# A change to a kernel

A Trainium2 kernel in raw Bass. Each change is traced through the code before it is run; then its result is given, and at the end why.

## The inputs

From the reference program:

~~~python
D_MODEL = 1024
BATCH = 1
SEQ = 256
DEPTH = 1
DEC_BATCH = 8
DEC_SEQ = 4
PAST_LEN = 1024
PAGE_SIZE = 128
ATT_HEAD_DIM = 64
ATT_WIDTH = D_MODEL // 2
ATT_HEADS = ATT_WIDTH // ATT_HEAD_DIM
DILATIONS = ((128, 1), (512, 4), (2048, 16))
MAX_WINDOW = 2048
ATT_BLOCK = 128
ROPE_DIM = ATT_HEAD_DIM // 4
ROPE_THETA = 500000.0
SSM_HEAD_DIM = 64
SSM_WIDTH = D_MODEL - ATT_WIDTH
SSM_HEADS = SSM_WIDTH // SSM_HEAD_DIM
SSM_GROUPS = 2
SSM_STATE = 128
CONV_WIDTH = 4
CONV_CH = SSM_WIDTH + 2 * SSM_GROUPS * SSM_STATE
SSM_CHUNK = 128
MIX_WIDTH = ATT_WIDTH + SSM_WIDTH
IN_WIDTH = 3 * ATT_WIDTH + SSM_WIDTH + SSM_HEADS + CONV_CH
N_MEM = 256
MEM_HEADS = 4
MEM_HEAD_DIM = 128
MEM_WIDTH = MEM_HEADS * MEM_HEAD_DIM
N_EXPERTS = 32
TOP_K = 4
D_FF = D_MODEL
SWIGLU_LIMIT = 7.0
SWIGLU_ALPHA = 1.702
MOE_BLOCK = 128
NORM_EPS = 1e-6
kernel_name = 'hymba_dilated_ssd_moe_decode_step'
~~~

The reference program's inputs, by name, type and shape:

~~~text
x_prompt: float32 [1, 256, 1024]
x_sample: float32 [8, 4, 1024]
cache_win_k: float32 [1, 8, 1024, 8, 64]
cache_win_v: float32 [1, 8, 1024, 8, 64]
state_conv: float32 [1, 8, 3, 1024]
state_ssm: float32 [1, 8, 8, 64, 128]
cache_mem_k: float32 [1, 8, 256, 4, 128]
cache_mem_v: float32 [1, 8, 256, 4, 128]
mem_prompt: float32 [1, 256, 1024]
norm_mix: float32 [1, 1024]
w_in: float32 [1, 1024, 3080]
q_gain: float32 [1, 64]
k_gain: float32 [1, 64]
conv_w: float32 [1, 4, 1024]
conv_b: float32 [1, 1024]
dt_bias: float32 [1, 8]
a_log: float32 [1, 8]
d_skip: float32 [1, 8]
ssm_out_gain: float32 [1, 512]
w_out: float32 [1, 1024, 1024]
norm_mem: float32 [1, 1024]
mem_in_gain: float32 [1, 1024]
w_mem_q: float32 [1, 1024, 512]
w_mem_k: float32 [1, 1024, 512]
w_mem_v: float32 [1, 1024, 512]
mem_q_gain: float32 [1, 128]
mem_k_gain: float32 [1, 128]
w_mem_o: float32 [1, 512, 1024]
norm_ffn: float32 [1, 1024]
w_router: float32 [1, 1024, 32]
b_router: float32 [1, 32]
w_gate_up: float32 [1, 32, 1024, 2048]
b_gate_up: float32 [1, 32, 2048]
w_down: float32 [1, 32, 1024, 1024]
b_down: float32 [1, 32, 1024]
~~~

## The kernel

This version passes the check below. Parts that the changes do not touch are left out, as marked.

~~~python
from contextlib import ExitStack
import concourse.bass as bass
import concourse.mybir as mybir
import numpy as np
F32 = mybir.dt.float32
I32 = mybir.dt.int32
U32 = mybir.dt.uint32
ALU = mybir.AluOpType
ACT = mybir.ActivationFunctionType
AX = mybir.AxisListType
P = 128
D = 1024
KT = D // P
SEQ = 256
NB = 8
NS = 4
NTS = NB * NS
PAST = 1024
NTOK = SEQ + NTS
ROWS = [P, P, NTS]
COL0 = [0, P, 2 * P]
AH, DH = 8, 64
SH, NST = 8, 128
MH, MD, NM = 4, 128, 256
NE, FF = 32, 1024
TOPK = 4
EPS = 1e-6
SLOTS = 64
NPASS_MAX = -(-NTOK // SLOTS)
INW = 3080
NEG = -1.0e30
ROPE_HALF = 8
UNIT = 4096
RING = 6
UNITS = (["q", "k", "v", "z", "xbc0", "xbc1", "h0", "scratch"]
# ... lines 36 to 38 left out
U = {n: i for i, n in enumerate(UNITS)}
def slot_loads(upto, slot):
    return sum({"s": 0, "p": 0, "K": 2, "V": 2, "m": 2}.get(UNITS[i][0], 1) for i in range(slot, upto, RING))
def constants():
# ... lines 43 to 60 left out
    ang_s = (PAST + np.tile(np.arange(NS), 2 * NB)).astype(f)[:, None] * inv[None, :]
# ... lines 62 to 64 left out
    def count(dist):
        return sum(((dist >= 0) & (dist % d == 0) & (dist <= w)).astype(f)
                   for w, d in ((128, 1), (512, 4), (2048, 16)))
    def log_count(n, scale):
        return np.where(n > 0, np.log(np.maximum(n, 1)) / scale, NEG).astype(f)
# ... lines 70 to 74 left out
    step = row % NS
# ... lines 76 to 79 left out
        nk = np.arange(NTS)
# ... lines 81 to 87 left out
def packed_constants():
    at, cols, parts = {}, 0, []
    for n, a in constants().items():
        r, w = a.shape
        at[n] = (r, cols, w)
        full = np.zeros((P, w), np.float32)
        full[:r] = a
        parts.append(full)
        cols += w
    return at, np.concatenate(parts, 1)
ROWP = [("q_gain", DH), ("k_gain", DH), ("dt_bias", SH), ("a_log", SH), ("d_skip", SH), ("mem_q_gain", MD),
        ("mem_k_gain", MD), ("b_router", NE), ("norm_ffn", D)]
COLP = [("norm_mix", 8), ("norm_mem", 8), ("mem_in_gain", 8), ("norm_ffn_c", 8), ("ssm_out_gain", 4),
        ("conv_b", 8), ("conv_w", 32), ("qk_gain_s", DH)]
def offsets(pairs):
    at, c = {}, 0
    for n, w in pairs:
        at[n] = (c, w)
        c += w
    return at, c
def build(nc, a, o, until=99):
    const_at, const_np = packed_constants()
    NC = const_np.shape[1]
    row_at, NR = offsets(ROWP)
    col_at, NCP = offsets(COLP)
    with ExitStack() as ctx:
        def sb(name, shape, dt=F32):
            return ctx.enter_context(nc.sbuf_tensor(name, shape, dt))
        sems = {}
        def sem(name):
            if name not in sems:
                sems[name] = ctx.enter_context(nc.semaphore(name))
            return sems[name]
        ring = sb("ring", [P, RING, UNIT])
        X = sb("X", [P, 3, D])
        CN = sb("CN", [P, NC])
        RP = sb("RP", [P, NR])
        CP = sb("CP", [P, NCP])
        mixT = sb("mixT", [P, 8, NTOK])
        WDT = sb("WDT", [P, KT, SH])
        WR = sb("WR", [P, KT, NE])
# ... lines 129 to 131 left out
        AR = 18800
        arena = sb("arena", [P, AR])
        PS = ctx.enter_context(nc.psum_tensor("PS", [P, 8, 512], F32))
        def cst(n):
            r, c, w = const_at[n]
            return CN[0:r, c:c + w]
        def rowp(n, rows=P):
            c, w = row_at[n]
            return RP[0:rows, c:c + w]
        def colp(n):
            c, w = col_at[n]
            return CP[:, c:c + w]
        def ar(at, *dims):
            n = int(np.prod(dims))
            assert at + n <= AR, (at, dims)
            v = arena[:, at:at + n]
            if len(dims) == 1:
                return v
            names = "abcde"[:len(dims)]
            return v.rearrange("p (" + " ".join(names) + ") -> p " + " ".join(names),
                               **{names[i]: dims[i] for i in range(len(dims))})
        def sm(at, *dims):
            n = int(np.prod(dims))
            assert at + n <= 512
            v = small[:, at:at + n]
            if len(dims) == 1:
                return v
            names = "abcde"[:len(dims)]
            return v.rearrange("p (" + " ".join(names) + ") -> p " + " ".join(names),
                               **{names[i]: dims[i] for i in range(len(dims))})
        def slot(name, *dims):
            v = ring[:, (U[name] if isinstance(name, str) else name) % RING, 0:int(np.prod(dims))]
            if len(dims) == 1:
                return v
            names = "abcde"[:len(dims)]
            return v.rearrange("p (" + " ".join(names) + ") -> p " + " ".join(names),
                               **{names[i]: dims[i] for i in range(len(dims))})
        ident = cst("ident")
        XN = ar(0, 3, D)
        hT = ar(3072, KT, NTOK)
        QK = ar(5376, 2, 2, AH, DH)
        QKS = ar(7424, AH, DH)
        V = ar(7936, 3, AH * DH)
        Z = ar(9472, 3, 512)
        XP = ar(11008, 8, 3 + SEQ)
        XS = ar(13080, 8, NB, 3 + NS)
        QSC = ar(13528, 2 * AH, DH)
        CVS = ar(14552, 8, NTS)
        TAIL = ar(14808, 8, 27)
        CONVO = ar(15024, D)
        UT = ar(16496, 8, NTOK)
        SC = ar(17000, D)
        QB = ar(0, 4, NB, NTS)
# ... lines 185 to 187 left out
        SCO = [ar(5376, 8, P), ar(3200, 8, SEQ)]
        PT = ar(13528, 2, 8, P)
        XB = ar(11008, 3, 768)
        XD = ar(1152, 3, 512)
        XDE = ar(2688, 3, 512)
        HT0 = ar(4224, 512)
        CM = ar(4736, 2, NB, NTS)
        SEG = ar(5376, SH, P)
        DTRI = ar(6400, SH, P)
        DREP = ar(6912, SH, DH)
        STM = ar(7424, 2, P)
        Y = ar(13528, 3, 512)
        HOUT = ar(15064, 4, NST)
        YSQ = ar(15576, 512)
        BNM = ar(16496, 2, NB, P)
        KTB = ar(1152, 2, 4, 5 * P)
        SS = ar(6272, 5 * P + NTS)
        PTS = ar(6944, 6, P)
        HMT = ar(5376, KT, NM)
        MK = ar(7424, 2, MH, MD)
        MV = ar(8448, 2, MH * MD)
        MKT = ar(9472, MH, NM)
        MQ = ar(10496, 3, MH, MD)
        QMT = ar(12032, MH, NTOK)
        QMB = ar(13184, MH, NB, 32)
        SMM = ar(14208, MH, NM)
        MOM = ar(14208, MH * MD)
        PTM = ar(15232, 2, MH, P)
        KTM = ar(16256, 2, MH, NM)
        MP = ar(16256, 2, D)
        SS2 = ar(10496, NM)
        OT = mixT[:, 0:MH, :]
        BGU = ar(5376, 2 * FF)
        BD = ar(7424, D)
        XG = ar(13736, 512)
        XT = ar(8448, KT, SLOTS)
        AT = ar(8960, 4, P)
        YB = ar(9472, 512)
        LP = ar(14640, NTOK)
        LAST_BANKS = ((6, 7), (2, 3), (4, 5))
        SW = ar(14248, 3 * P)
        SEL = ar(10272, 3, SLOTS)
        SELW = ar(10464, 3, 2, SLOTS)
        G1 = ar(10848, 2, SLOTS * 4)
        SG = ar(11360, 2, SLOTS * 4)
        U1 = ar(11872, 2, SLOTS * 4)
        AC = ar(12384, 512)
        EROW = ar(12896, SLOTS)
        POSM = ar(12960, NE + 1, 3)
        GW = ar(13060, NE + 1, 3)
        MSK = ar(13160, 3, NE)
        LG = ar(13256, 3, NE)
        OH4 = ar(13352, 3, TOPK, NE)
        CUM = 256
        SSQ = sm(0, 3)
        RS = sm(3, 3)
        SSH = sm(8, 48)
        DTR = sm(56, 3, SH)
        DTA = sm(80, 3, SH)
        DTV = sm(104, 3, SH)
        ACU = sm(128, 3, SH)
        EAC = sm(152, 3, SH)
        TOE = sm(176, 3, SH)
        DT1 = sm(200, 3, SH)
        AEX = sm(224, SH)
        DEC1 = sm(232, SH)
        DECS = sm(240, 4, NB)
        MX = sm(272, 3, 8)
        NMX = sm(296, 3, 8)
        DEN = sm(320, 3, 8)
        RDEN = sm(344, 3, 8)
        TOPV = sm(368, 3, 8)
        TOPF = sm(392, 3, 8)
        TOPW = sm(416, 3, TOPK)
        CNT = sm(428, 4)
        NPF = sm(432, 1)
        TS = sm(436, 8)
        HD = sm(444, 8)
        block = ctx.enter_context(nc.Block())
        @block.tensor
        def _(pe):
            mm = nc.tensor.matmul
            def transpose_rows(src, tiles, n0, free=None):
                for t in tiles:
                    pe.wait_ge(sem("rows_normed"), n0 + t + 1)
                    n = ROWS[t]
                    for k in range(KT):
                        bank, col = (2 * t + k // 4, k % 4 * P) if t < 2 else (4, k * n)
                        last = nc.tensor.transpose(PS[:, bank, col:col + n], src[0:n, t, k * P:(k + 1) * P],
                                                   ident[0:n, 0:n])
                    last.then_inc(sem("rows_turned"), 1)
            def loaded(name):
                u = U[name]
                pe.wait_ge(sem(f"slot{u % RING}_loaded"), 16 * slot_loads(u + 1, u % RING))
# ... lines 282 to 378 left out
            def turn_probs(i, banks):
                pe.wait_ge(sem("probs_ready"), i + 1)
                for j in range(i + 1):
                    for s in range(8):
                        last = nc.tensor.transpose(PS[:, banks[2 * j + s // 4], s % 4 * P:(s % 4 + 1) * P],
                                                   SCO[i][:, s, j * P:(j + 1) * P], ident)
                last.then_inc(sem("probs_turned"), 1)
            def weigh_values(i, bank):
                pe.wait_ge(sem("probs_kept"), i + 1)
                for s in range(8):
                    b, c = s // 2, s % 2
                    p, e = 2 * (b // 2) + c, b % 2
                    h = 2 * p + e
                    for j in range(i + 1):
                        last = mm(PS[64 * e:64 * e + 64, bank, p * P:(p + 1) * P], V[:, j, h * DH:(h + 1) * DH],
                                  PT[:, j, s, :], start=j == 0, stop=j == i)
                last.then_inc(sem("att_ready"), 1)
# ... lines 396 to 405 left out
            def turn_states(b0, b1):
                for b in range(b0, b1):
                    if b >= 2:
                        pe.wait_ge(sem("h0t_kept"), b - 1)
                    for p in range(4):
                        last = nc.tensor.transpose(PS[:, 1 + b % 2, p * P:(p + 1) * P], H0[:, b, p, :], ident)
                    last.then_inc(sem("h0_turned"), 1)
            H0T = slot("scratch", NB, 512)
            for t in range(3):
# ... lines 415 to 417 left out
                else:
                    pe.wait_ge(sem("att_kept"), 2)
                    pe.wait_ge(sem("probs_kept"), 2)
                for g in range(2):
# ... lines 422 to 440 left out
                if t == 2:
                    pe.wait_ge(sem("h0t_kept"), NB)
                    pe.wait_ge(sem("cm_ready"), 1)
                    for g in range(2):
                        for b in range(NB):
                            last = mm(PS[0:NTS, 7, g * 256:(g + 1) * 256], CM[:, g, b, :],
                                      H0T[:, b, g * 256:(g + 1) * 256], start=b == 0, stop=b == NB - 1)
                    last.then_inc(sem("y_carried_ready"), 1)
                pe.wait_ge(sem("decay_ready"), t + 1)
                for h in range(SH):
# ... lines 451 to 486 left out
            for g in range(2):
                for bb in range(2):
                    for b in range(2):
                        name = f"K{4 * g + 2 * bb + b}"
                        loaded(name)
                        K = slot(name, 5, 512)
# ... lines 493 to 539 left out
                last.then_inc(sem("att_rows_ready"), 1)
                pe.wait_ge(sem("att_rows_kept"), g + 1)
                for p in range(4):
                    last = mm(PS[:, 0, p * NTS + 16 * g:p * NTS + 16 * g + 16], SS[:, p * P:(p + 1) * P],
                              cst("token16"), start=True, stop=True)
                last.then_inc(sem("att_s_ready"), 1)
            def project_rows(lhs, nk, w_of, sem_out):
                for t in range(2):
                    for half in range(2):
                        w = w_of(half)
                        for k in range(nk):
                            last = mm(PS[:, 2 * t + half, :], lhs[:, k, t * P:(t + 1) * P], w(k),
                                      start=k == 0, stop=k == nk - 1)
                        last.then_inc(sem(sem_out), 1)
                for k in range(nk):
                    for c in range(4):
                        last = mm(PS[32 * c:32 * c + 32, 4, 0:256], lhs[:, k, SEQ:NTOK],
                                  w_of(c // 2)(k)[:, c % 2 * 256:(c % 2 + 1) * 256],
                                  start=k == 0, stop=k == nk - 1, tile_position=(0, 32 * c))
                last.then_inc(sem(sem_out), 1)
            def wout(half):
                w = slot(f"wout{half}", KT, 512)
                return lambda k: w[:, k, :]
            loaded("wout0")
            loaded("wout1")
            pe.wait_ge(sem("mix_ready"), 1)
            pe.wait_ge(sem("y_turned_kept"), 3)
            project_rows(mixT, 8, wout, "mixed_ready")
            for t in range(2):
                pe.wait_ge(sem("rows_normed"), 3 + t + 1)
                if t == 1:
                    pe.wait_ge(sem("hm_kept"), 1)
                else:
                    pe.wait_ge(sem("probs_s_kept"), 4)
                    pe.wait_ge(sem("scores_s_kept"), 2)
                for k in range(KT):
                    last = nc.tensor.transpose(PS[:, 5 + k // 4, k % 4 * P:(k % 4 + 1) * P],
                                               XN[:, t, k * P:(k + 1) * P], ident)
                last.then_inc(sem("hm_turned"), 1)
            pe.wait_ge(sem("hm_kept"), 2)
            for n in range(4):
                kv, t = n // 2, n % 2
                name = ("wmk", "wmv")[kv]
                loaded(name)
                w = slot(name, KT, 512)
                if n == 2:
                    pe.wait_ge(sem("mkv_kept"), 1)
                if n == 3:
                    pe.wait_ge(sem("mkv_kept"), 2)
                for k in range(KT):
                    last = mm(PS[:, (5, 6, 7, 5)[n], :] if n != 2 else PS[:, 7, :], HMT[:, k, t * P:(t + 1) * P],
                              w[:, k, :], start=k == 0, stop=k == KT - 1)
                last.then_inc(sem("mkv_ready"), 1)
            pe.wait_ge(sem("mk_normed"), 1)
            pe.wait_ge(sem("mkv_kept"), 4)
            for t in range(2):
                for h in range(MH):
                    last = nc.tensor.transpose(PS[:, 6 + t, h * P:(h + 1) * P], MK[:, t, h, :], ident)
                last.then_inc(sem("mk_turned"), 1)
            pe.wait_ge(sem("residual_ready"), 3)
            transpose_rows(XN, (0, 1, 2), 5)
            pe.wait_ge(sem("cols_ready"), 6)
# ... lines 602 to 610 left out
                    last = mm(PS[32 * h:32 * h + 32, 2, 0:MD], hT[:, k, SEQ:NTOK], w[:, k, h * MD:(h + 1) * MD],
                              start=k == 0, stop=k == KT - 1, tile_position=(0, 32 * h))
            last.then_inc(sem("mq_ready"), 1)
            for t in range(3):
                n = ROWS[t]
                pe.wait_ge(sem("mq_normed"), t + 1)
                for h in range(MH):
                    last = nc.tensor.transpose(PS[:, 3 + t, h * n:(h + 1) * n], MQ[0:n, t, h, :], ident[0:n, 0:n])
                last.then_inc(sem("mq_turned"), 1)
            pe.wait_ge(sem("mk_turned_kept"), 2)
            pe.wait_ge(sem("mq_turned_kept"), 4)
            for i in range(2):
# ... lines 623 to 626 left out
            for i in range(2):
# ... lines 628 to 634 left out
                if i == 1:
                    pe.wait_ge(sem("mo_kept"), 1)
                for h in range(MH):
                    for j in range(2):
# ... lines 639 to 641 left out
            for g in range(2):
                for u in range(2):
                    name = f"mem{2 * g + u}"
                    loaded(name)
                    M = slot(name, 2, 2, 2, MH * MD)
# ... lines 647 to 668 left out
                if g == 0:
                    pe.wait_ge(sem("mo_kept"), 2)
                for j in range(2):
                    for b in range(4):
                        M = slot(f"mem{2 * g + b // 2}", 2, 2, 2, MH * MD)
# ... lines 674 to 680 left out
                last.then_inc(sem("mo_ready"), 1)
            def wmo(half):
                w = slot("wmo", MH, D)
                return lambda k: w[:, k, half * 512:(half + 1) * 512]
            pe.wait_ge(sem("mo_kept"), 3)
            loaded("wmo")
            project_rows(OT, MH, wmo, "mixed_ready")
            pe.wait_ge(sem("residual_ready"), 6)
            transpose_rows(XN, (0, 1, 2), 8)
            pe.wait_ge(sem("cols_ready"), 9)
# ... lines 691 to 702 left out
            def gate_up_biases(n):
                pe.wait_ge(sem("erow_ready"), n + 1)
                for nb, half in halves:
                    c = half * 1024 + nb * 512
                    mm(PS[64 * half:64 * half + 64, nb, :], EROW[0:NE, :], BGU[0:NE, c:c + 512],
                       start=True, stop=False, tile_position=(0, 64 * half))
# ... lines 709 to 722 left out
            def gather(n):
                pe.wait_ge(sem("sel_ready"), n + 1)
                for t in range(3):
                    m = ROWS[t]
                    for half in range(2):
                        last = mm(PS[64 * half:64 * half + 64, 2, :], SEL[0:m, t, :],
                                  XN[0:m, t, half * 512:(half + 1) * 512], start=t == 0, stop=t == 2,
                                  tile_position=(0, 64 * half))
                last.then_inc(sem("gathered"), 1)
            def turn_gathered(n):
                pe.wait_ge(sem("xg_kept"), n + 1)
                for c in range(4):
                    last = nc.tensor.transpose(PS[:, 2, c * P:(c + 1) * P], XG[:, c * P:(c + 1) * P], ident)
                last.then_inc(sem("xg_turned"), 1)
            def scatter(n, t, banks=(6, 7)):
                if banks == (6, 7):
                    pe.wait_ge(sem("scatter_added"), n + 1)
                for half in range(2):
                    r = slice(64 * half, 64 * half + 64)
                    last = mm(PS[:, banks[half], :], SW[r, t * P:(t + 1) * P], YB[r, :],
                              start=True, stop=True)
                last.then_inc(sem("scattered"), 1)
# ... lines 745 to 812 left out
        def _(dve):
            v = nc.vector
            own, roots = [0], [0]
            def step(ins):
                own[0] += 1
                ins.then_inc(sem("dve_steps"), 1)
            def settle():
                dve.wait_ge(sem("dve_steps"), own[0])
            def bc(ap, axis, n):
                ap = ap.unsqueeze(axis)
                shape = list(ap.shape)
                shape[axis] = n
                return ap.to_broadcast(shape)
            def inverse_root(dst):
                roots[0] += 1
                dve.wait_ge(sem("roots_ready"), roots[0])
                step(v.reciprocal(dst, dst))
                settle()
            def norm_rows(src, t, gain=None):
                n = ROWS[t]
                inverse_root(RS[0:n, t:t + 1])
                if gain is None:
                    ins = v.tensor_scalar(XN[0:n, t, :], src[0:n, t, :], RS[0:n, t:t + 1], None, ALU.mult)
                else:
                    ins = v.scalar_tensor_tensor(XN[0:n, t, :], src[0:n, t, :], RS[0:n, t:t + 1], gain[0:n],
                                                 ALU.mult, ALU.mult)
                ins.then_inc(sem("rows_normed"), 1)
            def keep_columns(n0, gain=None):
                for t in range(3):
                    n = ROWS[t]
                    dve.wait_ge(sem("rows_turned"), n0 + t + 1)
                    for b in range(2):
                        src = (PS[:, 2 * t + b, :] if t < 2 else PS[:, 4, 4 * b * n:4 * (b + 1) * n])
                        src = src.rearrange("p (k n) -> p k n", k=4)
                        dst = hT[:, 4 * b:4 * b + 4, COL0[t]:COL0[t] + n]
                        if gain is None:
                            ins = v.tensor_copy(dst, src)
                        else:
                            ins = v.tensor_tensor(dst, src, bc(colp(gain)[:, 4 * b:4 * b + 4], 2, n), ALU.mult)
                        if b:
                            ins.then_inc(sem("cols_ready"), 1)
            def head_norm(x, n, heads, width, gain, scratch):
                sq = scratch[0:n, 0:heads, :]
                step(v.tensor_tensor(sq, x, x, ALU.mult))
                settle()
                ss = SSH[0:n, 0:heads]
                v.tensor_reduce(ss, sq, AX.X, ALU.add).then_inc(sem("head_squares_ready"), 1)
                inverse_root(ss)
                step(v.tensor_tensor(x, x, bc(ss, 2, width), ALU.mult))
                settle()
            def rope(x, n, heads, cos, sin, scratch):
                r = ROPE_HALF
                x1, x2 = x[:, :, 0:r], x[:, :, r:2 * r]
                c, s = bc(cos, 1, heads), bc(sin, 1, heads)
                t = [scratch[0:n, 0:heads, i * r:(i + 1) * r] for i in range(4)]
                step(v.tensor_tensor(t[0], x1, c, ALU.mult))
                step(v.tensor_tensor(t[1], x2, s, ALU.mult))
                step(v.tensor_tensor(t[2], x2, c, ALU.mult))
                step(v.tensor_tensor(t[3], x1, s, ALU.mult))
                settle()
                step(v.tensor_tensor(x1, t[0], t[1], ALU.subtract))
                return v.tensor_tensor(x2, t[2], t[3], ALU.add)
# ... lines 875 to 896 left out
            v.tensor_tensor(DTR[0:NTS, 2, :], PS[0:NTS, 1, 16:24], rowp("dt_bias", NTS),
                            ALU.add).then_inc(sem("dt_raw_kept"), 1)
            dve.wait_ge(sem("proj_kept"), 9)
            x = QKS[0:64]
# ... lines 901 to 946 left out
            for i in range(2):
# ... lines 948 to 950 left out
                dst = SCO[i].rearrange("p (b c) k -> p b c k", c=2)
                v.tensor_tensor(dst, src, bc(bc(cst(f"bias{i}"), 1, 2), 1, 4), ALU.add).then_inc(sem("scores_kept"), 1)
                dve.wait_ge(sem("scores_kept"), i + 1)
                step(v.tensor_reduce(MX[:, i, :], SCO[i], AX.X, ALU.max))
# ... lines 955 to 997 left out
            for t in range(3):
# ... lines 999 to 1007 left out
                acu = bc(ACU[0:n, t, :].rearrange("p (a h) -> p a h", a=2), 3, n)
                v.tensor_tensor(seg, src, acu, ALU.subtract).then_inc(sem("seg_kept"), 1)
                dve.wait_ge(sem("seg_kept"), t + 1)
                v.tensor_scalar(SEG[0:n, :, 0:n], SEG[0:n, :, 0:n], 0.0, None, ALU.min).then_inc(sem("seg_ready"), 1)
# ... lines 1012 to 1020 left out
                                     bc(rowp("d_skip", n), 2, DH), ALU.mult))
                if t:
                    dve.wait_ge(sem("y_carried_ready"), t)
                    step(v.tensor_tensor(YSQ[0:n].rearrange("p (h d) -> p h d", h=SH),
                                         PS[0:n, 7, :].rearrange("p (h d) -> p h d", h=SH),
                                         bc(EAC[0:n, t, :], 2, DH), ALU.mult))
                    settle()
                    step(v.tensor_tensor(y, y, YSQ[0:n], ALU.add))
                settle()
                dve.wait_ge(sem("y_within_ready"), t + 1)
                v.tensor_tensor(y, y, PS[0:n, 6, :], ALU.add).then_inc(sem("y_kept"), 1)
                dve.wait_ge(sem("y_kept"), t + 1)
                dve.wait_ge(sem("z_silu_ready"), t + 1)
                v.tensor_tensor(y, y, Z[0:n, t, :], ALU.mult).then_inc(sem("y_gated"), 1)
                if t < 2:
                    dve.wait_ge(sem("chunk_state_ready"), t + 1)
                    if t == 1:
                        h3 = HT0.rearrange("p (h d) -> p h d", h=SH)
                        step(v.tensor_tensor(h3, h3, bc(DEC1, 2, DH), ALU.mult))
                        settle()
                        v.tensor_tensor(HT0, HT0, PS[:, 0, :], ALU.add).then_inc(sem("state_ready"), 1)
                    else:
                        v.tensor_copy(HT0, PS[:, 0, :]).then_inc(sem("state_ready"), 1)
# ... lines 1044 to 1046 left out
            for n in range(8):
# ... lines 1048 to 1050 left out
                v.tensor_tensor(dst, dst, PS[:, 4 + n % 2, :].rearrange("p (b n) -> p b n", b=4),
                                ALU.add).then_inc(sem("h_updated"), 1)
            dve.wait_ge(sem("y_gated"), 3)
            inverse_root(RS)
# ... lines 1055 to 1064 left out
            for g in range(2):
                dve.wait_ge(sem("scores_s_ready"), 2 * g + 2)
                if g:
                    dve.wait_ge(sem("att_s_ready"), 1)
                step(v.tensor_tensor(SS[:, 0:512], PS[:, 6, :], cst("bias_past")[:, 0:512], ALU.add))
                step(v.tensor_tensor(SS[:, 512:640], PS[:, 7, 0:P], cst("bias_past")[:, 512:640], ALU.add))
                v.tensor_tensor(SS[:, 640:672], PS[:, 7, P:P + NTS], cst(f"bias_new{g}"),
                                ALU.add).then_inc(sem("scores_s_kept"), 1)
                settle()
                dve.wait_ge(sem("scores_s_kept"), g + 1)
# ... lines 1075 to 1084 left out
                v.tensor_tensor(SS[:, 0:512].rearrange("p (h d) -> p h d", h=AH),
                                PS[:, 1, :].rearrange("p (h d) -> p h d", h=AH), bc(HD, 2, DH),
                                ALU.mult).then_inc(sem("att_rows_kept"), 1)
            def add_rows(n0, t):
                if t < 2:
                    for half in range(2):
                        dve.wait_ge(sem("mixed_ready"), n0 + 2 * t + half + 1)
                        x = X[:, t, half * 512:(half + 1) * 512]
                        ins = v.tensor_tensor(x, x, PS[:, 2 * t + half, :], ALU.add)
                        if not half:
                            step(ins)
                else:
                    dve.wait_ge(sem("mixed_ready"), n0 + 5)
                    for c in range(4):
                        x = X[0:NTS, 2, c * 256:(c + 1) * 256]
                        ins = v.tensor_tensor(x, PS[32 * c:32 * c + 32, 4, 0:256], x, ALU.add)
                        if c < 3:
                            step(ins)
                ins.then_inc(sem("residual_ready"), 1)
                settle()
            for t in range(3):
                add_rows(0, t)
            dve.wait_ge(sem("att_s_ready"), 2)
            dve.wait_ge(sem("mem_loaded"), 16)
            for t in range(2):
                norm_rows(MP, t)
            for t in range(2):
                dve.wait_ge(sem("hm_turned"), t + 1)
                for b in range(2):
                    ins = v.tensor_tensor(HMT[:, 4 * b:4 * b + 4, t * P:(t + 1) * P],
                                          PS[:, 5 + b, :].rearrange("p (k n) -> p k n", k=4),
                                          bc(colp("mem_in_gain")[:, 4 * b:4 * b + 4], 2, P), ALU.mult)
                ins.then_inc(sem("hm_kept"), 1)
            dve.wait_ge(sem("mkv_kept"), 2)
            x = MK.rearrange("p t h d -> p (t h) d")
            head_norm(x, P, 8, MD, None, SMM.rearrange("p h (a d) -> p (h a) d", a=2))
            v.tensor_tensor(x, x, bc(rowp("mem_k_gain"), 1, 8), ALU.mult).then_inc(sem("mk_normed"), 1)
            for t in range(3):
                norm_rows(X, t)
            keep_columns(3, "norm_mem")
            for t in range(3):
                n = ROWS[t]
                dve.wait_ge(sem("mq_kept"), t + 1)
                head_norm(MQ[0:n, t], n, MH, MD, None, SMM[:, :, 0:MD])
                v.tensor_tensor(MQ[0:n, t], MQ[0:n, t], bc(rowp("mem_q_gain", n), 1, MH),
                                ALU.mult).then_inc(sem("mq_normed"), 1)
            def memory_max(i, src, cols):
                step(v.tensor_reduce(MX[:, 0, cols], src, AX.X, ALU.max))
                settle()
                v.tensor_scalar(NMX[:, 0, cols], MX[:, 0, cols], -MD ** -0.5, None,
                                ALU.mult).then_inc(sem("max_ready"), 1)
# ... lines 1136 to 1165 left out
            def select(n, e):
                if n is not None:
                    dve.wait_ge(sem("gathered"), n)
                v.tensor_tensor(SEL, bc(cst("iota64"), 1, 3), bc(POSM[:, bass.ds(e, 1), :].rearrange("p a t -> p (a t)"), 2, SLOTS),
                                ALU.is_equal).then_inc(sem("sel_ready"), 1)
            def expert_row(e):
                v.tensor_scalar(EROW[0:NE, :], cst("ones")[0:NE, 0:SLOTS], cst("expert")[0:NE, bass.ds(e, 1)], None,
                                ALU.mult).then_inc(sem("erow_ready"), 1)
# ... lines 1174 to 1206 left out
            settle()
            v.tensor_reduce(MSK, OH4.rearrange("p t j e -> p t e j"), AX.X, ALU.add).then_inc(sem("routed"), 1)
            dve.wait_ge(sem("routed"), 1)
            step(v.tensor_tensor(OH4, OH4, bc(TOPW, 3, NE), ALU.mult))
            settle()
            v.tensor_reduce(GW[:, 0:NE, :].rearrange("p e t -> p t e"), OH4.rearrange("p t j e -> p t e j"), AX.X,
                            ALU.add).then_inc(sem("gw_ready"), 1)
            dve.wait_ge(sem("ranks_ready"), 1)
            pos = POSM[:, 0:NE, :].rearrange("p e t -> p t e")
# ... lines 1216 to 1227 left out
            settle()
            v.tensor_scalar(npass_i[:, 0:1], NPF, 1.0, None, ALU.add).then_inc(sem("npass_ready"), 1)
            dve.wait_ge(sem("npass_ready"), 1)
            npass = dve.value_load(npass_i[0:1, 0:1], min_val=1, max_val=NPASS_MAX)
            with dve.Fori(0, npass) as r:
                with dve.Fori(0, NE) as e:
                    it = r * NE + e
                    q = r * (NE + 1) + e
                    select(q + 1, e + 1)
                    def add_rows(t):
                        n = ROWS[t]
                        dve.wait_ge(sem("scattered"), 3 * q + t + 1)
                        x = X[0:n, t, :].rearrange("p (b c) -> p b c", b=2)
                        v.tensor_tensor(x, x, PS[0:n, 6:8, :], ALU.add).then_inc(sem("scatter_added"), 1)
                    add_rows(0)
                    expert_row(e + 1)
# ... lines 1244 to 1251 left out
                    v.scalar_tensor_tensor(AC, U1.rearrange("p b c -> p (b c)"), 1.0, SG.rearrange("p b c -> p (b c)"),
                                           ALU.add, ALU.mult).then_inc(sem("act_ready"), 1)
                    posb = bc(bc(POSM[:, bass.ds(e, 1), :].rearrange("p a t -> p (a t)"), 2, 2), 3, SLOTS)
                    gwb = bc(bc(GW[:, bass.ds(e, 1), :].rearrange("p a t -> p (a t)"), 2, 2), 3, SLOTS)
# ... lines 1256 to 1261 left out
                for t in range(3):
                    n, b = ROWS[t], LAST_BANKS[t][0]
                    dve.wait_ge(sem("scattered"), last + t + 1)
                    x = X[0:n, t, :].rearrange("p (b c) -> p b c", b=2)
                    v.tensor_tensor(x, x, PS[0:n, b:b + 2, :], ALU.add).then_inc(sem("scatter_added"), 1)
                dve.wait_ge(sem("gathered"), (r + 1) * (NE + 1))
                v.tensor_scalar(POSM, POSM, float(SLOTS), None, ALU.subtract).then_inc(sem("slots_moved"), 1)
# ... lines 1269 to 1273 left out
        def _(act):
            s = nc.scalar
            heads_rooted = [0]
            def root(dst, sums, width):
                s.activation(dst, sums, ACT.Sqrt, scale=1.0 / width, bias=cst("eps")[0:dst.shape[0], :]
                             ).then_inc(sem("roots_ready"), 1)
            def root_heads(rows, heads, width):
                heads_rooted[0] += 1
                act.wait_ge(sem("head_squares_ready"), heads_rooted[0])
                root(SSH[0:rows, 0:heads], SSH[0:rows, 0:heads], width)
            rows_squared = [0]
            def square_rows(src, t):
                n = ROWS[t]
                rows_squared[0] += 1
                s.activation(XN[0:n, t, :], src[0:n, t, :], ACT.Square,
                             accum_out=SSQ[0:n, t:t + 1]).then_inc(sem("rows_squared"), 1)
                act.wait_ge(sem("rows_squared"), rows_squared[0])
                root(RS[0:n, t:t + 1], SSQ[0:n, t:t + 1], D)
            def square_y(t):
                n = ROWS[t]
                s.activation(Z[0:n, t, :], Y[0:n, t, :], ACT.Square,
                             accum_out=SSQ[0:n, t:t + 1]).then_inc(sem("y_squared"), 1)
# ... lines 1296 to 1320 left out
            def silu_conv(m, tokens, convolved):
                act.wait_ge(sem("conv_ready"), convolved)
                s.activation(UT[:, m, tokens], UT[:, m, tokens], ACT.Silu,
                             bias=colp("conv_b")[:, m:m + 1]).then_inc(sem("conv_silu_ready"), 1)
# ... lines 1325 to 1375 left out
            for i in range(2):
# ... lines 1377 to 1391 left out
                s.copy(mixT[:, 0:4, i * P:(i + 1) * P],
                       PS[:, (4, 7)[i], :].rearrange("p (c q) -> p c q", c=4)).then_inc(sem("att_kept"), 1)
            H0T = slot("scratch", NB, 512)
            act.wait_ge(sem("proj_ready"), 9)
            for t in range(3):
                n = ROWS[t]
                if t < 2:
                    for b in range(4 * t, 4 * t + 4):
                        act.wait_ge(sem("h0_turned"), b + 1)
                        s.copy(H0T[:, b, :], PS[:, 1 + b % 2, :]).then_inc(sem("h0t_kept"), 1)
                act.wait_ge(sem("seg_ready"), t + 1)
                s.activation(SEG[0:n, :, 0:n], SEG[0:n, :, 0:n], ACT.Exp).then_inc(sem("seg_exp_ready"), 1)
# ... lines 1404 to 1425 left out
                s.copy(PTS[0:NTS, 5, :], PS[0:NTS, 4, P:2 * P]).then_inc(sem("probs_s_kept"), 1)
            act.wait_ge(sem("att_s_ready"), 2)
            s.copy(mixT[:, 0:4, SEQ:NTOK],
                   PS[:, 0, 0:P].rearrange("p (c n) -> p c n", c=4)).then_inc(sem("mix_ready"), 1)
            act.wait_ge(sem("mem_loaded"), 16)
            for t in range(2):
                square_rows(MP, t)
            for n in range(4):
                act.wait_ge(sem("mkv_ready"), n + 1)
                dst = MK[:, n % 2].rearrange("p h d -> p (h d)") if n < 2 else MV[:, n % 2, :]
                s.copy(dst, PS[:, (5, 6, 7, 5)[n], :]).then_inc(sem("mkv_kept"), 1)
            root_heads(P, 8, MD)
            act.wait_ge(sem("hm_turned"), 2)
            for t in range(3):
                act.wait_ge(sem("residual_ready"), t + 1)
                square_rows(X, t)
            for t in range(2):
                act.wait_ge(sem("mk_turned"), t + 1)
                s.copy(MKT[:, :, t * P:(t + 1) * P],
                       PS[:, 6 + t, :].rearrange("p (h n) -> p h n", h=MH)).then_inc(sem("mk_turned_kept"), 1)
            for t in range(3):
                n = ROWS[t]
                act.wait_ge(sem("mq_ready"), t + 1)
# ... lines 1449 to 1451 left out
                    for h in range(MH):
                        ins = s.copy(MQ[0:n, t, h, :], PS[32 * h:32 * h + 32, 2, 0:MD])
                    ins.then_inc(sem("mq_kept"), 1)
            for t in range(3):
                root_heads(ROWS[t], MH, MD)
            for t in range(2):
                act.wait_ge(sem("mq_turned"), t + 1)
                s.copy(QMT[:, :, t * P:(t + 1) * P],
# ... lines 1460 to 1466 left out
            for i in range(2):
# ... lines 1468 to 1479 left out
                s.copy(OT[:, :, i * P:(i + 1) * P],
                       PS[:, 2 + 2 * i, :].rearrange("p (h q) -> p h q", h=MH)).then_inc(sem("mo_kept"), 1)
            for g in range(2):
                for n in range(8 * g, 8 * g + 8):
# ... lines 1484 to 1493 left out
            act.wait_ge(sem("mo_ready"), 4)
            s.copy(OT[:, :, SEQ:NTOK], PS[:, 4, 0:P].rearrange("p (h n) -> p h n", h=MH)).then_inc(sem("mo_kept"), 1)
            act.wait_ge(sem("rows_turned"), 6)
            for t in range(3):
                act.wait_ge(sem("residual_ready"), 4 + t)
                square_rows(X, t)
            act.wait_ge(sem("logits_ready"), 1)
# ... lines 1501 to 1503 left out
            def keep_gathered(n):
                act.wait_ge(sem("gathered"), n + 1)
                s.copy(XG, PS[:, 2, :]).then_inc(sem("xg_kept"), 1)
            def keep_columns(n):
                act.wait_ge(sem("xg_turned"), n + 1)
                s.copy(XT.rearrange("p (h c) s -> p c h s", h=2),
                       PS[:, 2, :].rearrange("p (c h s) -> p c h s", c=4, h=2)).then_inc(sem("xt_ready"), 1)
# ... lines 1511 to 1529 left out
        def _(pool):
            g_ = nc.gpsimd
            def bc(ap, axis, n):
                ap = ap.unsqueeze(axis)
                shape = list(ap.shape)
                shape[axis] = n
                return ap.to_broadcast(shape)
# ... lines 1537 to 1600 left out
            pool.wait_ge(sem("att_s_ready"), 2)
            g_.memset(QMB, 0.0).then_inc(sem("pool_cleared"), 1)
            pool.wait_ge(sem("mkv_kept"), 4)
            pool.dma_start(o["mem_v_prompt"][0, 0].rearrange("(t p) h d -> p t (h d)", p=P), MV
                           ).then_inc(sem("mem_stored"), 16)
            pool.wait_ge(sem("mk_normed"), 1)
            pool.dma_start(o["mem_k_prompt"][0, 0].rearrange("(t p) h d -> p t (h d)", p=P),
                           MK.rearrange("p t h d -> p t (h d)")).then_inc(sem("mem_stored"), 16)
            pool.wait_ge(sem("mk_turned"), 2)
# ... lines 1610 to 1616 left out
        def _(sp):
# ... lines 1618 to 1659 left out
            def wait_freed(u):
                name = UNITS[u - RING]
                sp.wait_ge(sem(freed[name][0]), freed[name][1])
            for u, name in enumerate(UNITS):
# ... lines 1664 to 1667 left out
                if name.startswith("mem"):
                    i = int(name[3:])
                    M = slot(name, 2, 4, MH * MD)
# ... lines 1671 to 1686 left out
            def load_expert(j, e):
                src = gu[e, j] if j < 4 else dn[e, j - 4]
                dst = slot(j, 2, 2 * FF) if j < 4 else slot(j, 4, D)
                if not isinstance(e, int):
                    src = (gu[bass.ds(e, 1), j] if j < 4 else dn[bass.ds(e, 1), j - 4]).rearrange("a p t n -> (a p) t n")
                sp.dma_start(dst, src).then_inc(sem(f"slot{j}_loaded"), 16)
# ... lines 1693 to 1699 left out
            def next_expert(used, e):
                for j in range(RING):
                    if j == 3:
                        sp.wait_ge(sem("gate_up_ready"), used + 1)
                    elif j == 5:
                        sp.wait_ge(sem("down_ready"), used + 1)
                    else:
                        sp.wait_ge(sem("expert_units_used"), 4 * used + (j + 1 if j < 3 else 4))
                    load_expert(j, e)
# ... lines 1709 to 1727 left out
OUTS = [("y_prompt", (1, SEQ, D)), ("y_sample", (NB, NS, D)),
# ... lines 1729 to 1733 left out
WHOLE = ["x_prompt", "x_sample", "cache_win_k", "cache_win_v", "state_conv", "state_ssm", "cache_mem_k",
         "cache_mem_v", "mem_prompt", "w_in", "w_out", "w_mem_q", "w_mem_k", "w_mem_v", "w_mem_o", "w_router",
         "w_gate_up", "b_gate_up", "w_down", "b_down"]
def lay_out(inputs):
    arrays = {n: np.ascontiguousarray(inputs[n]) for n in WHOLE}
    arrays["consts"] = packed_constants()[1]
    row = [np.asarray(inputs[n]).reshape(1, -1) for n, _ in ROWP]
    arrays["row_params"] = np.ascontiguousarray(np.concatenate(row, 1))
    def columns(x):
        return np.asarray(x).reshape(-1, P).T
    gains = np.concatenate([np.tile(np.asarray(inputs["q_gain"]).reshape(1, -1), (32, 1)),
                            np.tile(np.asarray(inputs["k_gain"]).reshape(1, -1), (96, 1))], 0)
    col = [columns(inputs[n]) for n in ("norm_mix", "norm_mem", "mem_in_gain", "norm_ffn", "ssm_out_gain", "conv_b")]
    arrays["col_params"] = np.ascontiguousarray(np.concatenate(col + [columns(inputs["conv_w"]), gains], 1))
    return arrays
def kernel(**inputs):
# ... lines 1750 to 1753 left out
    for n, x in lay_out(inputs).items():
        arrays[f"in_{n}"] = x
        a[n] = nc.dram_tensor(f"in_{n}", x.shape, mybir.dt.from_np(x.dtype), kind="ExternalInput").ap()
    for n, shape in OUTS:
        o[n] = nc.dram_tensor(f"out_{n}", shape, F32, kind="ExternalOutput").ap()
# ... lines 1759 to 1762 left out
~~~

## The check

Each version is built for the chip and then run in the instruction-level simulator with its race detector on. The run must end, and the outputs must be finite and agree with the reference within bounds. A version can fail by a data race, a semaphore race, a deadlock, NaN or inf, wrong values, a read of memory that it has not written, or a refusal by the build. The simulator fills memory that was never written with NaN and refuses most reads of bytes that still belong to an earlier tile.

## Change 1, to the kernel above

~~~diff
--- before.py
+++ after.py
@@ -217,6 +217,7 @@
         MP = ar(16256, 2, D)
         SS2 = ar(10496, NM)
         OT = mixT[:, 0:MH, :]
+        MKV_BANKS = (5, 6, 7, 5)
         BGU = ar(5376, 2 * FF)
         BD = ar(7424, D)
         XG = ar(13736, 512)
@@ -443,8 +444,10 @@
                     pe.wait_ge(sem("cm_ready"), 1)
                     for g in range(2):
                         for b in range(NB):
-                            last = mm(PS[0:NTS, 7, g * 256:(g + 1) * 256], CM[:, g, b, :],
-                                      H0T[:, b, g * 256:(g + 1) * 256], start=b == 0, stop=b == NB - 1)
+                            r = 32 * (b % 4)
+                            last = mm(PS[r:r + 32, 7, g * 256:(g + 1) * 256], CM[:, g, b, :],
+                                      H0T[:, b, g * 256:(g + 1) * 256], start=b < 4, stop=b >= 4,
+                                      tile_position=(0, r))
                     last.then_inc(sem("y_carried_ready"), 1)
                 pe.wait_ge(sem("decay_ready"), t + 1)
                 for h in range(SH):
@@ -540,11 +543,13 @@
                 last.then_inc(sem("att_rows_ready"), 1)
                 pe.wait_ge(sem("att_rows_kept"), g + 1)
                 for p in range(4):
-                    last = mm(PS[:, 0, p * NTS + 16 * g:p * NTS + 16 * g + 16], SS[:, p * P:(p + 1) * P],
+                    last = mm(PS[:, 2, p * NTS + 16 * g:p * NTS + 16 * g + 16], SS[:, p * P:(p + 1) * P],
                               cst("token16"), start=True, stop=True)
                 last.then_inc(sem("att_s_ready"), 1)
-            def project_rows(lhs, nk, w_of, sem_out):
+            def project_rows(lhs, nk, w_of, sem_out, sample_ready):
                 for t in range(2):
+                    if t:
+                        pe.wait_ge(sem(sample_ready[0]), sample_ready[1])
                     for half in range(2):
                         w = w_of(half)
                         for k in range(nk):
@@ -562,40 +567,33 @@
                 return lambda k: w[:, k, :]
             loaded("wout0")
             loaded("wout1")
-            pe.wait_ge(sem("mix_ready"), 1)
             pe.wait_ge(sem("y_turned_kept"), 3)
-            project_rows(mixT, 8, wout, "mixed_ready")
+            pe.wait_ge(sem("att_kept"), 2)
+            project_rows(mixT, 8, wout, "mixed_ready", ("mix_ready", 1))
             for t in range(2):
                 pe.wait_ge(sem("rows_normed"), 3 + t + 1)
-                if t == 1:
-                    pe.wait_ge(sem("hm_kept"), 1)
-                else:
+                if t == 0:
                     pe.wait_ge(sem("probs_s_kept"), 4)
                     pe.wait_ge(sem("scores_s_kept"), 2)
+                else:
+                    pe.wait_ge(sem("residual_ready"), 1)
                 for k in range(KT):
-                    last = nc.tensor.transpose(PS[:, 5 + k // 4, k % 4 * P:(k % 4 + 1) * P],
+                    last = nc.tensor.transpose(PS[:, (5, 6, 7, 0)[2 * t + k // 4], k % 4 * P:(k % 4 + 1) * P],
                                                XN[:, t, k * P:(k + 1) * P], ident)
                 last.then_inc(sem("hm_turned"), 1)
-            pe.wait_ge(sem("hm_kept"), 2)
             for n in range(4):
                 kv, t = n // 2, n % 2
                 name = ("wmk", "wmv")[kv]
                 loaded(name)
                 w = slot(name, KT, 512)
-                if n == 2:
+                if n < 2:
+                    pe.wait_ge(sem("hm_kept"), n + 1)
+                elif n == 3:
                     pe.wait_ge(sem("mkv_kept"), 1)
-                if n == 3:
-                    pe.wait_ge(sem("mkv_kept"), 2)
                 for k in range(KT):
-                    last = mm(PS[:, (5, 6, 7, 5)[n], :] if n != 2 else PS[:, 7, :], HMT[:, k, t * P:(t + 1) * P],
+                    last = mm(PS[:, MKV_BANKS[n], :], HMT[:, k, t * P:(t + 1) * P],
                               w[:, k, :], start=k == 0, stop=k == KT - 1)
                 last.then_inc(sem("mkv_ready"), 1)
-            pe.wait_ge(sem("mk_normed"), 1)
-            pe.wait_ge(sem("mkv_kept"), 4)
-            for t in range(2):
-                for h in range(MH):
-                    last = nc.tensor.transpose(PS[:, 6 + t, h * P:(h + 1) * P], MK[:, t, h, :], ident)
-                last.then_inc(sem("mk_turned"), 1)
             pe.wait_ge(sem("residual_ready"), 3)
             transpose_rows(XN, (0, 1, 2), 5)
             pe.wait_ge(sem("cols_ready"), 6)
@@ -611,6 +609,12 @@
                     last = mm(PS[32 * h:32 * h + 32, 2, 0:MD], hT[:, k, SEQ:NTOK], w[:, k, h * MD:(h + 1) * MD],
                               start=k == 0, stop=k == KT - 1, tile_position=(0, 32 * h))
             last.then_inc(sem("mq_ready"), 1)
+            pe.wait_ge(sem("mk_normed"), 1)
+            pe.wait_ge(sem("mkv_kept"), 4)
+            for t in range(2):
+                for h in range(MH):
+                    last = nc.tensor.transpose(PS[:, 6 + t, h * P:(h + 1) * P], MK[:, t, h, :], ident)
+                last.then_inc(sem("mk_turned"), 1)
             for t in range(3):
                 n = ROWS[t]
                 pe.wait_ge(sem("mq_normed"), t + 1)
@@ -682,9 +686,9 @@
             def wmo(half):
                 w = slot("wmo", MH, D)
                 return lambda k: w[:, k, half * 512:(half + 1) * 512]
-            pe.wait_ge(sem("mo_kept"), 3)
+            pe.wait_ge(sem("mo_kept"), 2)
             loaded("wmo")
-            project_rows(OT, MH, wmo, "mixed_ready")
+            project_rows(OT, MH, wmo, "mixed_ready", ("mo_kept", 3))
             pe.wait_ge(sem("residual_ready"), 6)
             transpose_rows(XN, (0, 1, 2), 8)
             pe.wait_ge(sem("cols_ready"), 9)
@@ -1021,8 +1025,16 @@
                                      bc(rowp("d_skip", n), 2, DH), ALU.mult))
                 if t:
                     dve.wait_ge(sem("y_carried_ready"), t)
+                    src = PS[0:n, 7, :]
+                    if t == 2:
+                        step(v.tensor_copy(YSQ[0:n], src))
+                        for c in range(1, 4):
+                            settle()
+                            step(v.tensor_tensor(YSQ[0:n], PS[32 * c:32 * c + 32, 7, :], YSQ[0:n], ALU.add))
+                        settle()
+                        src = YSQ[0:n]
                     step(v.tensor_tensor(YSQ[0:n].rearrange("p (h d) -> p h d", h=SH),
-                                         PS[0:n, 7, :].rearrange("p (h d) -> p h d", h=SH),
+                                         src.rearrange("p (h d) -> p h d", h=SH),
                                          bc(EAC[0:n, t, :], 2, DH), ALU.mult))
                     settle()
                     step(v.tensor_tensor(y, y, YSQ[0:n], ALU.add))
@@ -1102,25 +1114,25 @@
                             step(ins)
                 ins.then_inc(sem("residual_ready"), 1)
                 settle()
-            for t in range(3):
-                add_rows(0, t)
             dve.wait_ge(sem("att_s_ready"), 2)
             dve.wait_ge(sem("mem_loaded"), 16)
             for t in range(2):
                 norm_rows(MP, t)
+            for t in range(3):
+                add_rows(0, t)
             for t in range(2):
                 dve.wait_ge(sem("hm_turned"), t + 1)
                 for b in range(2):
                     ins = v.tensor_tensor(HMT[:, 4 * b:4 * b + 4, t * P:(t + 1) * P],
-                                          PS[:, 5 + b, :].rearrange("p (k n) -> p k n", k=4),
+                                          PS[:, (5, 6, 7, 0)[2 * t + b], :].rearrange("p (k n) -> p k n", k=4),
                                           bc(colp("mem_in_gain")[:, 4 * b:4 * b + 4], 2, P), ALU.mult)
                 ins.then_inc(sem("hm_kept"), 1)
+            for t in range(3):
+                norm_rows(X, t)
             dve.wait_ge(sem("mkv_kept"), 2)
             x = MK.rearrange("p t h d -> p (t h) d")
             head_norm(x, P, 8, MD, None, SMM.rearrange("p h (a d) -> p (h a) d", a=2))
             v.tensor_tensor(x, x, bc(rowp("mem_k_gain"), 1, 8), ALU.mult).then_inc(sem("mk_normed"), 1)
-            for t in range(3):
-                norm_rows(X, t)
             keep_columns(3, "norm_mem")
             for t in range(3):
                 n = ROWS[t]
@@ -1426,23 +1438,20 @@
                 s.copy(PTS[0:NTS, 5, :], PS[0:NTS, 4, P:2 * P]).then_inc(sem("probs_s_kept"), 1)
             act.wait_ge(sem("att_s_ready"), 2)
             s.copy(mixT[:, 0:4, SEQ:NTOK],
-                   PS[:, 0, 0:P].rearrange("p (c n) -> p c n", c=4)).then_inc(sem("mix_ready"), 1)
+                   PS[:, 2, 0:P].rearrange("p (c n) -> p c n", c=4)).then_inc(sem("mix_ready"), 1)
             act.wait_ge(sem("mem_loaded"), 16)
             for t in range(2):
                 square_rows(MP, t)
+            act.wait_ge(sem("hm_turned"), 2)
+            for t in range(3):
+                act.wait_ge(sem("residual_ready"), t + 1)
+                square_rows(X, t)
             for n in range(4):
                 act.wait_ge(sem("mkv_ready"), n + 1)
                 dst = MK[:, n % 2].rearrange("p h d -> p (h d)") if n < 2 else MV[:, n % 2, :]
-                s.copy(dst, PS[:, (5, 6, 7, 5)[n], :]).then_inc(sem("mkv_kept"), 1)
-            root_heads(P, 8, MD)
-            act.wait_ge(sem("hm_turned"), 2)
-            for t in range(3):
-                act.wait_ge(sem("residual_ready"), t + 1)
-                square_rows(X, t)
-            for t in range(2):
-                act.wait_ge(sem("mk_turned"), t + 1)
-                s.copy(MKT[:, :, t * P:(t + 1) * P],
-                       PS[:, 6 + t, :].rearrange("p (h n) -> p h n", h=MH)).then_inc(sem("mk_turned_kept"), 1)
+                s.copy(dst, PS[:, MKV_BANKS[n], :]).then_inc(sem("mkv_kept"), 1)
+                if n == 1:
+                    root_heads(P, 8, MD)
             for t in range(3):
                 n = ROWS[t]
                 act.wait_ge(sem("mq_ready"), t + 1)
@@ -1452,8 +1461,11 @@
                     for h in range(MH):
                         ins = s.copy(MQ[0:n, t, h, :], PS[32 * h:32 * h + 32, 2, 0:MD])
                     ins.then_inc(sem("mq_kept"), 1)
-            for t in range(3):
-                root_heads(ROWS[t], MH, MD)
+                    for j in range(2):
+                        act.wait_ge(sem("mk_turned"), j + 1)
+                        s.copy(MKT[:, :, j * P:(j + 1) * P],
+                               PS[:, 6 + j, :].rearrange("p (h n) -> p h n", h=MH)).then_inc(sem("mk_turned_kept"), 1)
+                root_heads(n, MH, MD)
             for t in range(2):
                 act.wait_ge(sem("mq_turned"), t + 1)
                 s.copy(QMT[:, :, t * P:(t + 1) * P],
~~~

### Trace

1. Hunks in order.
- `MKV_BANKS = (5, 6, 7, 5)` is a Python tuple.
- Carried y at t=2: bank 7, four column tiles, `start=b < 4`, `stop=b >= 4`.
- Sample attention output: bank 0 becomes bank 2.
- `project_rows` gains a wait before t=1; the first call drops `mix_ready` up front and adds `att_kept` 2.
- hm transposes: banks (5,6) then (7,0); new gates `residual_ready` 1 and `hm_kept` n+1; the MK transposes move behind the MQ projection.
- Second `project_rows`: `mo_kept` 2, then 3.
- DVE: four quadrants of bank 7 are summed into YSQ; `norm_rows(MP)` moves before `add_rows`; `norm_rows(X)` moves before the MK head norm.
- ACT: bank 2 read, X squares before the mkv copies, head roots interleaved, MKT copies moved into the t=2 branch.

2. `MKV_BANKS` is defined in `build`, before the blocks. PE and ACT both index it with n = 0..3, giving banks 5, 6, 7, 5 as before.

3. Carried y on PE. For g=0, b=0 writes partitions 0-31, b=1 32-63, b=2 64-95, b=3 96-127, all with start. b=4..7 add in the same quadrants and b=7 ends quadrant 3. CM supplies 32 columns, so M=32 matches the tile. Does the start of g=1 spoil g=0? It clears written-bits over the bank in that quadrant, but the g=0 groups are finished and their data stays. Open groups lie in different quadrants, which the Trainium skill's page on PSUM calls independent. `y_carried_ready` is on the last matmul, and matmuls complete in order.

4. Could something still use rows 32-127 of bank 7? At t=1 DVE reads `PS[0:n, 7, :]` with n=128 in one instruction, so whatever ordered the old write of rows 0-31 behind that read orders the wider write too. Attention's bank 7 copy is `att_kept` 2, waited on by PE in the visible branch.

5. Carried y on DVE, t=2, n=32. The copy fills YSQ from rows 0-31; then c=1,2,3 each settle and add `PS[32 * c:32 * c + 32, 7, :]`. Each add has one PSUM and one SBUF input, so neither the two-PSUM-input limit nor the quadrant rule for two SBUF inputs is met. The final `settle()` precedes the multiply by EAC. The sum over quadrants is the sum over all eight b, so the value is unchanged up to rounding. YSQ's previous reader at t=1 was followed by `settle()`. All bank 7 reads precede `y_kept` 3 on DVE.

6. Bank 2 for sample attention. g=0 writes columns p*32..p*32+15, g=1 the next 16, and ACT reads 0:P after `att_s_ready` 2. So the g=0 half must survive all of g=1. Does K turning in g=1 write bank 2? The lines between `K = slot(name, 5, 512)` and `att_rows_ready` are left out. Visible banks there are 6 and 7 (scores), 1 (rows), 4 (part of the probabilities). An earlier bank 2 user, H0 turning, was read by `h0t_kept` 8, which PE waited on at t=2. The printed lines show no clash, but cannot exclude one.

7. First `project_rows`. t=0 writes banks 0 and 1. Bank 1: the DVE read is `att_rows_kept` 2, already waited on by PE. Bank 0: the chunk state read by DVE precedes that increment on the same FIFO engine, and the attention output is no longer there. Inputs: `mixT` columns 0-127 need `att_kept` and `y_turned_kept` 3; both are waited on. t=1 writes banks 2 and 3 after `mix_ready` 1, so ACT's bank 2 read is done. The sample part, bank 4, reads `mixT[:, k, SEQ:NTOK]` after the same wait. The ACT copy out of bank 4 is earlier on ACT than `mix_ready`.

8. hm transposes. t=0: banks 5 and 6 after `probs_s_kept` 4 and `scores_s_kept` 2. t=1: bank 7 was read before `scores_s_kept` 2; bank 0 was read by `add_rows(0, 0)`, whose second half carries `residual_ready` 1, and the first half precedes it on DVE. DVE reads (5,6), then (7,0), matching PE.

9. mkv. n=0 writes bank 5 after `hm_kept` 1, with HMT columns 0-127 ready. n=1 writes bank 6 after `hm_kept` 2. n=2 writes bank 7, whose hm read ended at `hm_kept` 2. n=3 rewrites bank 5 after `mkv_kept` 1. The removed waits `mkv_kept` 2 and `hm_kept` 2 up front protected nothing else in these banks. X row transposes use banks 0-4; bank 0 is free by `hm_kept` 2 and 1-4 by `residual_ready` 3.

10. Roots order. ACT: MP0, MP1, X0, X1, X2, MK heads, MQ0, MQ1, MQ2. DVE `inverse_root`: MP0, MP1, X0, X1, X2, MK, MQ0, MQ1, MQ2. They agree. RS and SSQ are rewritten for X only after `hm_turned` 2, which follows `rows_normed` 5 and so DVE's last use of RS for MP. XN tiles 0 and 1 are likewise read by PE before ACT squares X into them. `rows_normed` 4,5 are MP and 6,7,8 are X, as PE expects.

11. Is there a cycle? DVE `norm_rows(MP)` needs `att_s_ready` 2, `mem_loaded` and ACT roots, none needing `add_rows` in printed lines; the load itself is left out. `add_rows` needs `mixed_ready` 1..5, which PE produces after the `wout` loads, `y_turned_kept` 3, `att_kept` 2 and `mix_ready` 1, none of them behind `add_rows`. ACT squares X with `hm_turned` 2 and `residual_ready` 3, then copies mkv 0 and 1. PE at n=3 waits only for `mkv_kept` 1. ACT's MK root waits for DVE squares, which need `mkv_kept` 2, just issued. Then ACT copies n=2 and 3. It closes.

12. Moved MK transposes. PE waits `mk_normed` 1 and `mkv_kept` 4: banks 6 and 7 were read at n=1 and n=2. ACT at t=0 copies MQ0, then waits for the MQ0 squares; DVE gets there after `keep_columns`, fed by `rows_turned` 4..6. At t=2 ACT copies MQ, then waits `mk_turned`; PE issued those without needing MQ norms. `mk_turned_kept` 2 still precedes PE's scores. `mq_turned` takes banks 3, 4, 5; bank 5 is free at `mkv_kept` 4. Pool's `mk_turned` 2 wait only becomes later, and the MQ projection is not shown to need it. SSH is reused by DVE only after each settled multiply.

13. Second `project_rows`. t=0 writes banks 0 and 1 and reads OT columns below 256 under `mo_kept` 2. ACT may still read bank 4 for `mo_kept` 3; t=1 and the sample part wait for it. Any sample probabilities in banks 0-1 had to be evacuated before PE's own final mo matmuls.

14. Weighing. Semaphore totals match and every moved PSUM write in printed lines is closed. The riskiest access is `PS[:, 2, ...]` in step 6, which must last through hidden K turning; if that reused bank 2, wrong values would come first. For the printed moves, the bank 0 transpose is closed by `residual_ready` 1 and the bank 2 projection by `mix_ready` 1. The forecast is that the version passes.

Verdict before the run: it passes the check (chance of passing: 77 in 100).

### Result

The version passed the check.

## Why change 1 passed

A near version failed with a data race:

~~~text
PsumBankConflict: PSUM bank conflict (core 0): Activation READ(PS) and the earlier PE WRITE(PS) both use PSUM bank 0, partitions 0-31, and nothing orders them: the earlier instruction is PE instruction #786 and engine Activation is only synchronized with PE instructions through #778.
Prior Instruction I-1013 :  PE Matmult out=[dt.float32@PS_set:[[4096, 128], [1, 512]]] in=[dt.float32@ring_set+3584:[[24576, 128], [1, 512]], dt.float32@mixT_set+2016:[[2304, 128], [1, 128]]] start_tensor_calc=False stop_tensor_calc=True tile_size=(128, 128) tile_position=(0, 0)  update:S[mixed_ready]++1
[cut]
~~~

From that version to this one:

~~~diff
--- before.py
+++ after.py
@@ -544,9 +544,11 @@
                 pe.wait_ge(sem("att_rows_kept"), g + 1)
                 for p in range(4):
-                    last = mm(PS[:, 0, p * NTS + 16 * g:p * NTS + 16 * g + 16], SS[:, p * P:(p + 1) * P],
+                    last = mm(PS[:, 2, p * NTS + 16 * g:p * NTS + 16 * g + 16], SS[:, p * P:(p + 1) * P],
                               cst("token16"), start=True, stop=True)
                 last.then_inc(sem("att_s_ready"), 1)
             def project_rows(lhs, nk, w_of, sem_out, sample_ready):
                 for t in range(2):
+                    if t:
+                        pe.wait_ge(sem(sample_ready[0]), sample_ready[1])
                     for half in range(2):
                         w = w_of(half)
@@ -555,5 +557,4 @@
                                       start=k == 0, stop=k == nk - 1)
                         last.then_inc(sem(sem_out), 1)
-                pe.wait_ge(sem(sample_ready[0]), sample_ready[1])
                 for k in range(nk):
                     for c in range(4):
@@ -1438,5 +1439,5 @@
             act.wait_ge(sem("att_s_ready"), 2)
             s.copy(mixT[:, 0:4, SEQ:NTOK],
-                   PS[:, 0, 0:P].rearrange("p (c n) -> p c n", c=4)).then_inc(sem("mix_ready"), 1)
+                   PS[:, 2, 0:P].rearrange("p (c n) -> p c n", c=4)).then_inc(sem("mix_ready"), 1)
             act.wait_ge(sem("mem_loaded"), 16)
             for t in range(2):
~~~

The easiest place to break was the first `project_rows` call, which now starts before ACT has copied the sample attention out of PSUM. ACT's copy reads `PS[:, 2, 0:P]` and increments `mix_ready`. In `project_rows`, t=0 writes banks 0 and 1, and `if t: pe.wait_ge(sem(sample_ready[0]), sample_ready[1])` stands before t=1 writes banks 2 and 3. So bank 2 is rewritten only after the copy, and bank 0 no longer holds anything that ACT reads there.

The near version kept the attention output in bank 0 and waited only before the sample part. Its message names PE writing `PS` bank 0 from `mixT_set+2016`, updating `mixed_ready`, and an Activation read of bank 0 that nothing orders. An offset of 2016 is 7 × 288, so this is k=7 at t=0, with `stop_tensor_calc=True`. The write is #786, the eighth matmul after #778, so #778 is the last matmul before the call, the one that raises `att_s_ready` to 2. ACT has waited for that and for nothing later from PE, and its only PSUM read between that wait and its next wait on PE, `hm_turned`, is the copy of `PS[:, 0, 0:P]`. Both halves of the repair are needed: the bank moves to 2, and the wait moves ahead of the writes to bank 2.

The deciding rule is that two engines must not touch one PSUM bank and quadrant unordered. The message enforces it, and the Trainium skill's page on PSUM states it for the chip. Before the change, `pe.wait_ge(sem("mix_ready"), 1)` ahead of the whole call protected bank 0.

The trace in hindsight. The forecast was right. Step 7 decided it: banks 0 and 1 at t=0, then `mix_ready` before banks 2 and 3. Steps 8, 9 and 12 close the other moved writes in printed lines. Step 6 rested on the left-out K-turning lines; the pass settles, in the simulator, that nothing there spoils bank 2. Step 11 left the load of `mem_loaded` unseen, and the run's end settles that there is no deadlock. Step 13 argued bank 0 and 1 reuse in the second call from evacuation in left-out lines; the race-free run settles that for the simulator. Step 4 leaned on left-out waits between PE's bank 7 writes and earlier readers, settled likewise.

To carry over. When a wait is moved later inside a PE routine so that its first part can start early, list the PSUM banks that part writes and check that no other engine's pending read, guarded only by the moved wait, is in one of them.
